# A change to a kernel

A Trainium2 kernel in Tile for eight cores. Each change is traced through the code before it is run; then its result is given, and at the end why.

## The inputs

From the reference program:

~~~python
D_MODEL = 1024
BATCH = 1
SEQ = 2048
DEPTH = 1
CHUNK = 64
RET_HEADS = 4
RET_DK = 128
RET_DV = 128
GDN_HEADS = 4
GDN_DK = 128
GDN_DV = 128
CONV_WIDTH = 4
D_FF = 4 * D_MODEL
ROPE_BASE = 10000.0
NORM_EPS = 1e-6
RET_QK_W = RET_HEADS * RET_DK
RET_W = RET_HEADS * RET_DV
GDN_QK_W = GDN_HEADS * GDN_DK
GDN_W = GDN_HEADS * GDN_DV
MIX_W = RET_W + GDN_W
CONV_CH = 2 * GDN_QK_W + GDN_W
D_IN = 2 * RET_QK_W + 2 * RET_W + 2 * GDN_QK_W + 2 * GDN_W + 2 * GDN_HEADS
N_MOD = 6
kernel_name = "hybrid_retention_gdn_adaln_block"
_drawn_inputs = setup_float32
def setup_float32(seed: int = 0) -> dict:
    key = jax.random.key(0)
    ks = jax.random.split(key, 20)
    f32 = jnp.float32
    nrm = lambda k, shape, s: jax.random.normal(k, shape, f32) * s
    dt = jnp.exp(jax.random.uniform(ks[7], (DEPTH, GDN_HEADS), f32, np.log(1e-3), np.log(1e-1)))
    return {
        "x": nrm(ks[0], (BATCH, SEQ, D_MODEL), 1.0),
        "c": nrm(ks[1], (BATCH, D_MODEL), 1.0),
        "ada_w": nrm(ks[2], (DEPTH, D_MODEL, N_MOD * D_MODEL), 0.5 * D_MODEL ** -0.5),
        "ada_b": nrm(ks[3], (DEPTH, N_MOD * D_MODEL), 0.02),
        "norm_mix_w": 1.0 + nrm(ks[4], (DEPTH, D_MODEL), 0.02),
        "w_in": nrm(ks[5], (DEPTH, D_MODEL, D_IN), D_MODEL ** -0.5),
        "conv_w": nrm(ks[6], (DEPTH, CONV_WIDTH, CONV_CH), CONV_WIDTH ** -0.5),
        "a_log": jnp.log(jax.random.uniform(ks[8], (DEPTH, GDN_HEADS), f32, 1.0, 16.0)),
        "dt_bias": dt + jnp.log(-jnp.expm1(-dt)),
        "ret_norm_w": 1.0 + nrm(ks[9], (DEPTH, RET_W), 0.02),
        "gdn_norm_w": 1.0 + nrm(ks[10], (DEPTH, GDN_DV), 0.02),
        "w_out": nrm(ks[11], (DEPTH, MIX_W, D_MODEL), MIX_W ** -0.5),
        "norm_mlp_w": 1.0 + nrm(ks[12], (DEPTH, D_MODEL), 0.02),
        "w_ff1": nrm(ks[13], (DEPTH, D_MODEL, D_FF), D_MODEL ** -0.5),
        "w_ff2": nrm(ks[14], (DEPTH, D_FF, D_MODEL), D_FF ** -0.5),
        "norm_final_w": 1.0 + nrm(ks[15], (D_MODEL,), 0.02),
    }
def setup_float32(seed=0):
    import zlib
    import numpy as np
    out = dict(_drawn_inputs(seed))
    spreads = {}
    factors = {'norm_mix_w': 8.0,
     'a_log': 2.884,
     'ret_norm_w': 28.47,
     'gdn_norm_w': 27.304,
     'norm_mlp_w': 21.592,
     'norm_final_w': 7.884}
    for name, (base, spread) in spreads.items():
        noise = np.random.default_rng([zlib.crc32(name.encode()), seed]).standard_normal(out[name].shape)
        drawn = base * np.exp(spread * noise) if base else spread * noise
        out[name] = __import__('jax').numpy.asarray(drawn.astype(out[name].dtype))
    for name, factor in factors.items():
        out[name] = (out[name] * factor).astype(out[name].dtype)
    return out
def setup_inputs():
    return {k: jnp.asarray(v).astype(jnp.bfloat16) for k, v in setup_float32(0).items()}
~~~

## The kernel

This version passes the check below.

~~~python
import numpy as np
import ml_dtypes
from concourse import mybir
import concourse.bass as bass
from concourse.libnrt import ArmIdentity
from concourse.kernels.custom_comms.operand import get_peer_info
ACT = mybir.ActivationFunctionType
ALU = mybir.AluOpType
BF = mybir.dt.bfloat16
F32 = mybir.dt.float32
GROUPS = [list(range(8))]
NPBF = ml_dtypes.bfloat16
EPS = 1e-6
def input_shard_spec():
    return {}
def _consts():
    P = 128
    i = np.arange(P)
    tri = (i[:, None] <= i[None, :]).astype(np.float32)
    lev = np.zeros((P, 7, P), np.float32)
    for s in range(7):
        b = 1 << s
        a, c = i[:, None], i[None, :]
        blk = (a // (2 * b) == c // (2 * b)) & (a % (2 * b) >= b) & (c % (2 * b) < b)
        lev[:, s, :] = np.where(blk, -1.0, 0.0) + np.eye(P)
    gam = 1.0 - 2.0 ** (-5.0 - np.arange(4))
    lg = np.log(gam)
    rm = np.zeros((P, 4, 384), np.float64)
    t = np.arange(256)
    for st in range(2):
        s = st * 128 + i
        d = t[None, :] - s[:, None]
        same = (t[None, :] // 64) == (s[:, None] // 64)
        ok = same | (d > 0)
        for h in range(4):
            m = np.where(ok, np.exp(lg[h] * np.abs(d)), 0.0) * 128 ** -0.5
            if st == 0:
                rm[:, h, 0:256] = m
            else:
                rm[:, h, 256:384] = m[:, 128:256]
    qd = np.exp(lg[:, None] * (t[None, :] + 1.0))
    qd = np.broadcast_to(qd[None], (P, 4, 256))
    kd = np.exp(lg[None, None, :] * (255.0 - (np.arange(2)[None, :, None] * 128 + i[:, None, None]))) * 128 ** -0.5
    inv = 10000.0 ** (-np.arange(0, 128, 2, dtype=np.float32) / 128)
    ang = np.arange(2048, dtype=np.float32)[:, None] * inv[None, :].astype(np.float32)
    cs = np.stack([np.cos(ang), np.cos(ang), -np.sin(ang), np.sin(ang)], 1).reshape(2048, 256)
    pc = np.zeros((8, 2), np.float32)
    pc[:, 0] = np.exp(lg * 256.0)[np.arange(8) // 2]
    pc[:, 1] = (np.arange(8) > 0)
    neg = np.where(i[:, None] < i[None, :], 0.0, -3.0e38)
    f32c = np.concatenate([tri, neg, kd.reshape(P, 8)], 1)
    return dict(
        ident=np.eye(P, dtype=np.float32).astype(NPBF), f32c=f32c.astype(np.float32),
        lev=lev.astype(NPBF), rm=rm.astype(NPBF),
        qd=np.ascontiguousarray(qd).astype(NPBF),
        cs=cs.astype(NPBF), pc=pc)
def kernel(tc, ins, outs):
    nc = tc.nc
    E = mybir.EngineType
    with tc.manual_schedule(engines={E.PE, E.DVE, E.Activation, E.SP}):
        _body(tc, nc, ins, outs)
def _body(tc, nc, ins, outs):
    P = 128
    C = _consts()
    cd = {k: nc.inline_tensor(np.ascontiguousarray(v), name="cst_" + k) for k, v in C.items()}
    pid = nc.partition_id()
    x_d = ins["x"][0]
    w_in = ins["w_in"][0].rearrange("(k p) c -> p k c", p=P)
    w_o = ins["w_out"][0].rearrange("(k p) c -> p k c", p=P)
    w_1 = ins["w_ff1"][0].rearrange("(k p) c -> p k c", p=P)
    w_2 = ins["w_ff2"][0].rearrange("(k p) c -> p k c", p=P)
    out = outs[0][0]
    sbc = tc.sbuf_pool(name="sb", bufs=1)
    sb = sbc.__enter__()
    wpc = tc.sbuf_pool(name="wp", bufs=6)
    wp = wpc.__enter__()
    ppc = tc.psum_pool(name="ps", bufs=1)
    pp = ppc.__enter__()
    mxc = tc.sbuf_pool(name="mx", bufs=1)
    cur = [mxc.__enter__()]
    share = dict(wada="a4", sq="a4", xn="b4", R="b4", UW="c4", xh="d2", decT="d2",
                 xnh="e2", QgT="e2", VT="f2", QeT="f2", dg5="h4", eglI="h4", dg6="dg6", UWx="x")
    def T(shape, dt=BF, name=None):
        return sb.tile(shape, dt, name=name)
    def M(shape, dt=BF, name=None, tag=None, bufs=None):
        return cur[0].tile(shape, dt, name=name, tag=tag or share.get(name, name), bufs=bufs)
    def W(shape, dt=BF, name=None, tag=None, bufs=2):
        return cur[0].tile(shape, dt, name=name, tag=tag or name, bufs=bufs)
    PSB = {"f": 3, "z": 2, "x": 2, "m": 1}
    def PS(tag, shape=(128, 512), dt=F32):
        return pp.tile(list(shape), dt, name="ps" + tag, tag=tag, bufs=PSB[tag])
    mm = nc.tensor.matmul
    tr = nc.tensor.transpose
    V, S, G = nc.vector, nc.scalar, nc.gpsimd
    def bc(ap, n):
        return ap.unsqueeze(2).to_broadcast([ap.shape[0], ap.shape[1], n])
    def bch(ap, n):
        return ap.unsqueeze(1).to_broadcast([ap.shape[0], n, ap.shape[1]])
    S.preload_act_table_set("natural_log_exp_and_others")
    mT = T([P, 8, 256], BF, "mT")
    wz = mT[:, 0, 0:P]
    V.memset(wz, 0.0)
    onesf = T([P, P], F32, "onesf")
    onesb = T([P, 1], BF, "onesb")
    mhalf = T([P, 8], F32, "mhalf")
    phalf = T([P, 8], F32, "phalf")
    epst = T([P, 1], F32, "epst")
    ssx = T([P, 3], F32, "ssx")
    G.memset(epst[:], EPS)
    G.memset(ssx[:], 1.0)
    wada = M([P, 8, 256], BF, "wada")
    adw = ins["ada_w"][0].rearrange("(p k) c -> p k c", k=8)
    cc8 = T([P, 8], BF, "cc8")
    rows = T([58, P], BF, "rows")
    rowsL = T([12, P], BF, "rowsL")
    xs = T([P, 2, 1024], BF, "xs")
    xh = M([3, 1024], BF, "xh")
    prev = x_d.rearrange("(r n) d -> r n d", n=256)
    ident = T([P, P], BF, "ident")
    pc = T([P, 2], F32, "pc")
    wab = T([P, 8, 8], BF, "wab")
    adt = T([P, 2, 4], BF, "adt")
    f32c = T([P, 264], F32, "f32c")
    xd2 = x_d.rearrange("(r n p) d -> r n p d", p=P, n=2)
    adb = ins["ada_b"][0].rearrange("(m c) -> m c", c=P)
    nc.sync.dma_start(out=xs[:, 0], in_=x_d[bass.ds(pid * 256, 128), :])
    nc.sync.dma_start(out=xs[:, 1], in_=x_d[bass.ds(pid * 256 + 128, 128), :])
    nc.sync.dma_start(out=wada[:], in_=adw[:, :, bass.ds(pid * 256, 256)])
    nc.sync.dma_start(out=rows[56:58], in_=adb[bass.ds(pid * 2, 2), :])
    nc.sync.dma_start(out=xh[:], in_=prev[bass.ds((pid + 7) % 8, 1), 253:256, :].rearrange("a n d -> (a n) d"))
    S.dma_start(out=cc8[:], in_=ins["c"][0].rearrange("(p k) -> p k", k=8))
    S.dma_start(out=ident[:], in_=cd["ident"][:, :])
    S.dma_start(out=rows[0:8], in_=ins["norm_mix_w"][0].rearrange("(r p) -> r p", p=P))
    S.dma_start(out=rows[8:56], in_=ins["conv_w"][0].rearrange("w (r p) -> (w r) p", p=P))
    G.memset(mhalf[:], -0.5)
    G.memset(phalf[:], 0.5)
    G.memset(onesb[:], 1.0)
    G.memset(onesf[:], 1.0)
    G.dma_start(out=adt[:, 0], in_=ins["a_log"][0:1, :].to_broadcast([P, 4]))
    G.dma_start(out=adt[:, 1], in_=ins["dt_bias"][0:1, :].to_broadcast([P, 4]))
    G.dma_start(out=rowsL[0:8], in_=ins["norm_mlp_w"][0].rearrange("(r p) -> r p", p=P))
    tri, neg, kdr = f32c[:, 0:128], f32c[:, 128:256], f32c[:, 256:264]
    wt = {}
    def loadw(key, src, after=None):
        t = wp.tile([P, 8, 512], BF, name="wchunk", tag="w")
        if after is not None:
            V.tensor_copy(t[0:1, 0, 0:1], after)
        nc.sync.dma_start(out=t[:], in_=src)
        wt[key] = t
        return t
    def loadin(g, after=None):
        loadw(("in", g), w_in[:, :, g * 512:(g + 1) * 512], after)
    evA = T([P, 8, 2], F32, "evA")
    evB = T([P, 8, 4], F32, "evB")
    rcvG = M([P, 8, 192], BF, "rcvG")
    rcvR = M([P, 8, 64], BF, "rcvR")
    S0 = M([P, 8, P], BF, "S0")
    exc = tc.collective(replica_groups=GROUPS, shared_outs=[evA[:], evB[:], rcvG[:], rcvR[:], S0[:]], sems=5)
    ex = exc.__enter__()
    def gather(dst, src, k):
        inc = ex.remote_dma_broadcast_einops(dst[:], src[:], remote_sem=ex.sems[k], repeat="R p f -> S p R f")
        ex.wait_inc(ex.sems[k], inc, acquire=[dst[:]])
    def a2a(dst, src, k):
        inc = ex.remote_dma_broadcast_einops(dst[:], src[:], remote_sem=ex.sems[k], rearrange="R p S f -> S p R f")
        ex.wait_inc(ex.sems[k], inc, acquire=[dst[:]])
    gkt = wt[("in", 5)] = wp.tile([P, 8, 512], BF, name="wchunk", tag="w")
    nc.sync.dma_start(out=gkt[:, 4:8], in_=w_in[:, 4:8, 5 * 512:6 * 512])
    nc.sync.dma_start(out=gkt[:, 0:2], in_=w_in[:, 0:2, 5 * 512:6 * 512])
    nc.sync.dma_start(out=pc[:], in_=cd["pc"][bass.ds(pid, 1), :].to_broadcast([P, 2]))
    nc.sync.dma_start(out=rowsL[8:12], in_=adb[bass.ds(pid * 4 + 16, 4), :])
    def warm(n):
        ps = PS("z", [P, 4, P])
        for i in range(n):
            mm(ps[:, i % 4], lhsT=wz, rhs=wz, start=True, stop=True)
    junk = T([P, 1024], BF, "junk")
    ce = T([P, 8], F32, "ce")
    S.activation(ce[:], cc8[:], ACT.Exp, scale=-1.0)
    V.tensor_scalar(ce[:], ce[:], 1.0, None, ALU.add)
    V.reciprocal(ce[:], ce[:])
    sc = T([P, 8], BF, "sc")
    V.tensor_tensor(sc[:], cc8[:], ce[:], ALU.mult)
    def ada(wtile, nm, b0, name, tag):
        ps = PS(tag)
        for m in range(nm):
            for k in range(8):
                mm(ps[:, m:m + 1], lhsT=wtile[:, k, m * P:(m + 1) * P], rhs=sc[:, k:k + 1], start=(k == 0), stop=(k == 7))
        mine = T([P, nm], F32, name + "m")
        V.tensor_tensor(mine[:], ps[:, 0:nm], b0, ALU.add)
        return mine
    warm(48)
    S.activation(junk[:], xs[:, 0], ACT.Square, accum_out=ssx[:, 0:1])
    junk2 = M([P, 1024], BF, "junk2", tag="R2")
    V.scalar_tensor_tensor(junk2[:], xs[:, 1], 1.0, xs[:, 1], ALU.mult, ALU.mult, accum_out=ssx[:, 1:2])
    pr = PS("m", [P, 58], BF)
    tr(pr[:], rows[:], ident[0:58, 0:58])
    cols = T([P, 58], F32, "cols")
    V.tensor_copy(cols[:], pr[:])
    colsL = T([P, 12], F32, "colsL")
    hT = M([P, 8, 259], BF, "hT")
    xn = M([P, 2, 1024], BF, "xn")
    xnh = M([3, 1024], BF, "xnh")
    def rstd_act(dst, src, scale):
        S.activation(dst, src, ACT.Ln, scale=scale, bias=epst[0:src.shape[0], 0:1])
        S.activation(dst, dst, ACT.Exp, scale=-0.5)
    rx = T([P, 3], F32, "rx")
    rstd_act(rx[:, 0:2], ssx[:, 0:2], 1.0 / 1024)
    S.activation(junk[0:3], xh[:], ACT.Square, accum_out=ssx[0:3, 2:3])
    rstd_act(rx[0:3, 2:3], ssx[0:3, 2:3], 1.0 / 1024)
    for n in range(2):
        V.tensor_scalar(xn[:, n], xs[:, n], rx[:, n:n + 1], None, ALU.mult)
    warm(20)
    mineA = ada(wada, 2, cols[:, 56:58], "modA", "f")
    V.tensor_copy(gkt[0:1, 2, 0:1], mineA[0:1, 0:1])
    gather(evA, mineA, 0)
    modA = evA[:].rearrange("p r f -> p (r f)")
    nc.sync.dma_start(out=gkt[:, 2:4], in_=w_in[:, 2:4, 5 * 512:6 * 512])
    nc.sync.dma_start(out=wab[:], in_=w_in[:, :, 4096:4104])
    nc.sync.dma_start(out=f32c[:], in_=cd["f32c"][:, :])
    loadin(6)
    lev = M([P, 7, P], BF, "lev")
    nc.sync.dma_start(out=lev[:], in_=cd["lev"][:, :, :])
    wada2 = loadw("ada2", adw[:, :, bass.ds(pid * 512 + 2048, 512)])
    loadin(1)
    cs = T([P, 2, 2, 2, 64], BF, "cs")
    nc.sync.dma_start(out=cs[:].rearrange("p n a b f -> p n (a b f)"), in_=cd["cs"][bass.ds(pid * 256, 256), :].rearrange("(n p) f -> p n f", p=P))
    loadin(2)
    loadin(4)
    qdc = M([P, 4, 256], BF, "qdc")
    nc.sync.dma_start(out=qdc[:], in_=cd["qd"][:, :, :])
    rm = M([P, 4, 384], BF, "rm")
    nc.sync.dma_start(out=rm[:], in_=cd["rm"][:, :, :])
    gdnw = T([P, P], BF, "gdnw")
    nc.sync.dma_start(out=gdnw[:], in_=ins["gdn_norm_w"][0:1, :].to_broadcast([P, P]))
    retw = T([P, 512], BF, "retw")
    nc.sync.dma_start(out=retw[:], in_=ins["ret_norm_w"][0:1, :].to_broadcast([P, 512]))
    nfw = T([P, 1024], BF, "nfw")
    nc.sync.dma_start(out=nfw[:], in_=ins["norm_final_w"][:].unsqueeze(0).to_broadcast([P, 1024]))
    loadin(0)
    for n in range(2):
        loadw(("o", n), w_o[:, :, n * 512:(n + 1) * 512])
    loadin(7)
    loadin(3)
    V.tensor_scalar(xnh[:], xh[:], rx[0:3, 2:3], None, ALU.mult)
    pts = []
    for kk in range(2):
        pts.append(PS("x", [P, 4, 2, P], BF))
    for n in range(2):
        for k in range(8):
            tr(pts[k // 4][:, k % 4, n], xn[:, n, k * P:(k + 1) * P], ident[:])
    pth = PS("z", [P, 8, 4], BF)
    for k in range(8):
        tr(pth[:, k, 0:3], xnh[:, k * P:(k + 1) * P], ident[0:3, 0:3])
    warm(4)
    dg = {}
    for grp, cb in ((5, 4), (6, 8), (4, 0)):
        dg[grp] = M([P, 4, 4, P], BF, "dg%d" % grp)
        for h in range(4):
            for w in range(4):
                r = 8 + w * 12 + cb + h
                G.tensor_scalar(dg[grp][:, h, w], ident[:], cols[:, r:r + 1], 1.0, ALU.mult, ALU.mult)
    scA = T([P, 8], F32, "scA")
    V.scalar_tensor_tensor(scA[:], modA[:, 8:16], 1.0, cols[:, 0:8], ALU.add, ALU.mult)
    shA = modA[:, 0:8]
    def evac(k, eng):
        src = pts[k // 4][:, k % 4].rearrange("p n t -> p (n t)")
        if eng == 0:
            V.tensor_scalar(hT[:, k, 3:259], src, scA[:, k:k + 1], shA[:, k:k + 1], ALU.mult, ALU.add)
        else:
            S.activation(hT[:, k, 3:259], src, ACT.Identity, scale=scA[:, k:k + 1], bias=shA[:, k:k + 1])
    scAh = T([P, 2, 8], F32, "scAh")
    hh0 = T([P, 8, 3], F32, "hh0")
    evac(4, 1)
    V.tensor_scalar(scAh[:, 0], scA[:], pc[:, 1:2], None, ALU.mult)
    V.tensor_scalar(scAh[:, 1], shA, pc[:, 1:2], None, ALU.mult)
    V.tensor_tensor(hh0[:], pth[:, :, 0:3], bc(scAh[:, 0], 3), ALU.mult)
    V.tensor_tensor(hT[:, :, 0:3], hh0[:], bc(scAh[:, 1], 3), ALU.add)
    for k in (0, 5, 1, 6, 2, 7, 3):
        evac(k, k // 4)
    KQT = M([P, 2, 4, 256], BF, "KQT")
    VT = M([P, 4, 256], BF, "VT")
    cdst = {5: KQT[:, 0], 4: KQT[:, 1], 6: VT[:]}
    raws = {}
    def proj_f(grp, h):
        ps = PS("f", [P, 259])
        for i, k in enumerate((4, 0, 5, 1, 6, 2, 7, 3)):
            mm(ps[:], lhsT=wt[("in", grp)][:, k, h * P:(h + 1) * P], rhs=hT[:, k], start=(i == 0), stop=(i == 7))
            yield 108
        raws[(grp, h)] = ps
        if grp != 5:
            rawcp(grp, h)
    def rawcp(grp, h):
        raw = W([P, 259], BF, "raw", bufs=4)
        if grp == 5 or h % 2 == 0:
            V.tensor_copy(raw[:], raws[(grp, h)][:])
        else:
            S.copy(raw[:], raws[(grp, h)][:])
        raws[(grp, h)] = raw
    def conv_f(grp, hp):
        pc2 = PS("f", [P, 2, 256])
        for q in range(2):
            raw = raws.pop((grp, 2 * hp + q))
            for t in range(4):
                mm(pc2[:, q], lhsT=dg[grp][:, 2 * hp + q, t], rhs=raw[:, t:t + 256], start=(t == 0), stop=(t == 3))
                yield 107
        S.activation(cdst[grp][:, 2 * hp:2 * hp + 2], pc2[:], ACT.Silu)
    def run(gen):
        for _ in gen:
            pass
    adf = T([P, 2, 4], F32, "adf")
    V.tensor_copy(adf[:], adt[:])
    S.activation(adf[:, 0], adf[:, 0], ACT.Exp)
    run(proj_f(5, 0))
    rawcp(5, 0)
    pab = PS("m", [P, 2, 8])
    for n in range(2):
        for k in range(8):
            mm(pab[:, n], lhsT=hT[:, k, 3 + n * P:3 + (n + 1) * P], rhs=wab[:, k], start=(k == 0), stop=(k == 7))
    z = T([P, 2, 4], F32, "z")
    prL = PS("z", [P, 12], BF)
    tr(prL[:], rowsL[:], ident[0:12, 0:12])
    V.tensor_copy(colsL[:], prL[:])
    V.tensor_tensor(z[:], pab[:, :, 0:4], bch(adf[:, 1], 2), ALU.add)
    zn = T([P, 2, 4], F32, "zn")
    V.scalar_tensor_tensor(zn[:], z[:], -1.0, z[:], ALU.mult, ALU.min)
    S.activation(zn[:], zn[:], ACT.Exp)
    S.activation(zn[:], zn[:], ACT.Ln, bias=1.0)
    beta = T([P, 2, 4], F32, "beta")
    S.activation(beta[:], pab[:, :, 4:8], ACT.Exp, scale=-1.0)
    run(proj_f(5, 1))
    rawcp(5, 1)
    run(proj_f(5, 2))
    V.tensor_scalar(z[:], z[:], 0.0, None, ALU.max)
    V.scalar_tensor_tensor(z[:], z[:], -1.0, zn[:], ALU.mult, ALU.subtract)
    g = T([P, 2, 4], F32, "g")
    V.tensor_tensor(g[:], z[:], bch(adf[:, 0], 2), ALU.mult)
    g8 = g[:].rearrange("p n h -> p (n h)")
    V.tensor_scalar(beta[:], beta[:], 1.0, None, ALU.add)
    V.reciprocal(beta[:], beta[:])
    rawcp(5, 2)
    run(conv_f(5, 0))
    run(proj_f(5, 3))
    rawcp(5, 3)
    pgc = PS("z", [P, 2, 8])
    mm(pgc[:, 0], lhsT=tri, rhs=g8, start=True, stop=True)
    mm(pgc[:, 1], lhsT=onesf[:], rhs=g8, start=True, stop=True)
    run(conv_f(5, 1))
    prs = []
    for n in range(2):
        pr_ = PS("x", [P, 4, P])
        for h in range(4):
            c8 = n * 4 + h
            mm(pr_[:, h], lhsT=g8[:, c8:c8 + 1].to_broadcast([P, P]), rhs=tri, start=True, stop=True)
        prs.append(pr_)
    gc = T([P, 8], F32, "gc")
    V.tensor_copy(gc[:], pgc[:, 0])
    gl = T([P, 8], F32, "gl")
    V.tensor_copy(gl[:], pgc[:, 1])
    ekd = T([P, 8], F32, "ekd")
    V.tensor_tensor(ekd[:], gl[:], gc[:], ALU.subtract)
    egc = T([P, 8], F32, "egc")
    egl = T([P, 8], F32, "egl")
    decS = M([P, 2, 4, P], BF, "decS")
    decT = M([P, 2, 4, P], BF, "decT")
    E = M([P, 2, 4, P], BF, "E")
    sq = M([P, 2, 4, 256], BF, "sq")
    S.preload_act_table_set("natural_log_exp_and_others")
    for n in range(2):
        V.tensor_tensor(sq[:, 0, 2 * n:2 * n + 2], KQT[:, 0, 2 * n:2 * n + 2], KQT[:, 0, 2 * n:2 * n + 2], ALU.mult)
    for n in range(2):
        df = W([P, 4, P], F32, "df")
        for h in range(4):
            V.scalar_tensor_tensor(df[:, h], prs[n][:, h], gc[:, n * 4 + h:n * 4 + h + 1], neg, ALU.subtract, ALU.min)
        S.activation(decS[:, n], df[:], ACT.Exp)
    S.activation(egc[:], gc[:], ACT.Exp)
    S.activation(egl[:], gl[:], ACT.Exp)
    S.activation(ekd[:], ekd[:], ACT.Exp)
    for n in range(2):
        S.activation(E[:, n], prs[n][:], ACT.Exp)
    S.preload_act_table_set("silu_and_others")
    for n in range(2):
        G.tensor_tensor(decT[:, n], decS[:, n], bch(ident[:], 4), ALU.add)
    rq = T([P, 8], F32, "rq")
    QgT = M([P, 2, 4, P], BF, "QgT")
    R = M([P, 2, 4, 2, P], BF, "R")
    kd = M([P, 2, 4, P], BF, "kd")
    U = M([P, 2, 4, P], BF, "U")
    at = M([P, 2, 4, P], BF, "at")
    nk = T([P, 8], F32, "nk")
    bk = T([P, 8], F32, "bk")
    ssq = T([P, 2, 8], F32, "ssq")
    def sumsq(j, tag):
        ps = PS(tag, [P, 2, 4])
        for n in range(2):
            for h in range(4):
                mm(ps[:, n, h:h + 1], lhsT=sq[:, j, h, n * P:(n + 1) * P], rhs=onesb[:], start=True, stop=True)
        V.tensor_scalar(ssq[:, j], ps[:].rearrange("p a b -> p (a b)"), EPS, None, ALU.add)
    rv = M([P, 2, 4, P], BF, "rv")
    rkn = M([P, 2, 4, P], BF, "rkn")
    RT = {1: M([P, 4, 256], BF, "rkT"), 0: M([P, 4, 256], BF, "rqT")}
    rkT, rqT = RT[1], RT[0]
    qdT = M([P, 4, 256], BF, "qdT")
    pay = M([P, 8, 192], BF, "pay")
    payR = M([P, 8, 64], BF, "payR")
    rat = M([P, 4, 384], BF, "rat")
    gz = M([P, 2, 512], BF, "gz")
    rg = M([P, 2, 512], BF, "rg")
    UW = M([P, 2, 4, 2, P], BF, "UW")
    QeT = M([P, 2, 4, P], BF, "QeT")
    B1 = M([P, 4, P], BF, "B1")
    A1 = M([P, 4, P], BF, "A1")
    A2T = M([P, 4, P], BF, "A2T")
    Qt2 = M([P, 4, P], BF, "Qt2")
    eglI = M([P, 2, 4, P], BF, "eglI")
    gts = {}
    scM = T([P, 8], F32, "scM")
    shM = T([P, 8], F32, "shM")
    mark = {}
    tp = {}
    ros = {}
    def tokproj(grp, n):
        ps = PS("f")
        for k in range(8):
            mm(ps[:], lhsT=hT[:, k, 3 + n * P:3 + (n + 1) * P], rhs=wt[("in", grp)][:, k], start=(k == 0), stop=(k == 7))
            yield 214
        tp[(grp, n)] = ps
    def rotary(grp, n):
        ps = tp.pop((grp, n))
        raw = W([P, 4, 2, 64], BF, "rraw")
        S.copy(raw[:], ps[:].rearrange("p (h a d) -> p h a d", h=4, a=2))
        yield 300
        t1 = W([P, 4, P], BF, "rt1")
        t2 = W([P, 4, 2, 64], BF, "rt2")
        csn = cs[:, n, 0].rearrange("p a f -> p (a f)")
        V.tensor_tensor(t1[:], raw[:].rearrange("p h a d -> p h (a d)"), bch(csn, 4), ALU.mult)
        for a in range(2):
            V.tensor_tensor(t2[:, :, a], raw[:, :, 1 - a], bch(cs[:, n, 1, a], 4), ALU.mult)
        ro = W([P, 4, P], BF, "ro", bufs=3)
        V.tensor_tensor(ro[:], t1[:], t2[:].rearrange("p h a d -> p h (a d)"), ALU.add)
        ros[(grp, n)] = ro
        if grp == 1:
            G.tensor_tensor(rkn[:, n], ro[:], bc(kdr[:, n * 4:n * 4 + 4], P), ALU.mult)
    def rottr(grp, n):
        ro = ros.pop((grp, n))
        pt = PS("f", [P, 4, P], BF)
        for h in range(4):
            tr(pt[:, h], ro[:, h], ident[:])
            yield 54
        S.copy(RT[grp][:, :, n * P:(n + 1) * P], pt[:])
    def mix(*gens):
        gens = list(gens)
        while gens:
            for g_ in list(gens):
                c = next(g_, None)
                if c is None:
                    gens.remove(g_)
                else:
                    yield c
    def vpart():
        yield from proj_f(6, 0)
        yield from proj_f(6, 1)
        yield from proj_f(6, 2)
        yield from conv_f(6, 0)
        yield from proj_f(6, 3)
        for n in range(2):
            s4 = slice(n * 4, n * 4 + 4)
            tk = slice(n * P, (n + 1) * P)
            ptk = PS("f", [P, 4, P], BF)
            for h in range(4):
                tr(ptk[:, h], KQT[:, 0, h, tk], ident[:])
                yield 54
            for h in range(4):
                S.activation(R[:, n, h, 1], ptk[:, h], ACT.Copy, scale=egc[:, n * 4 + h:n * 4 + h + 1])
            V.tensor_tensor(kd[:, n], ptk[:], bc(ekd[:, s4], P), ALU.mult)
            if n == 0:
                yield from conv_f(6, 1)
        mineB = ada(wada2, 4, colsL[:, 8:12], "modB", "m")
        gather(evB, mineB, 1)
        yield 400
        for n in range(2):
            s4 = slice(n * 4, n * 4 + 4)
            tk = slice(n * P, (n + 1) * P)
            ptv = PS("f", [P, 4, P], BF)
            for h in range(4):
                tr(ptv[:, h], VT[:, h, tk], ident[:])
                yield 54
            V.tensor_tensor(R[:, n, :, 0], ptv[:], bc(nk[:, s4], P), ALU.mult)
            yield 200
        mark["v"] = 1
    def gates():
        modB = evB[:].rearrange("p r f -> p (r f)")
        V.scalar_tensor_tensor(scM[:], modB[:, 16:24], 1.0, colsL[:, 0:8], ALU.add, ALU.mult)
        V.tensor_copy(shM[:], modB[:, 8:16])
        mbf = T([P, 32], BF, "mbf")
        V.tensor_copy(mbf[:], modB)
        for j in (0, 24):
            gt = T([P, 1024], BF, "gate%d" % j)
            for hf in range(2):
                ps = PS("f", [P, 4, P])
                for q in range(4):
                    c_ = j + hf * 4 + q
                    mm(ps[:, q], lhsT=mbf[:, c_:c_ + 1].to_broadcast([P, P]), rhs=ident[:], start=True, stop=True)
                    yield 54
                S.copy(gt[:, hf * 512:(hf + 1) * 512], ps[:].rearrange("p a b -> p (a b)"))
                yield 300
            gts[j] = gt
            mark["gates"] = 1
    def gate_wo(n):
        for _ in range(n):
            hf, q = pieces.pop(0)
            wo_ = wt[("o", hf)][:, 2 * q:2 * q + 2]
            V.tensor_tensor(wo_, wo_, bch(gts[0][:, hf * 512:(hf + 1) * 512], 2), ALU.mult)
    pieces = [(hf, q) for hf in range(2) for q in range(4)]
    def filler():
        yield from vpart()
        yield from tokproj(1, 0)
        yield from mix(rotary(1, 0), tokproj(1, 1), gates())
        yield from mix(rotary(1, 1), tokproj(2, 0))
        S.copy(rv[:, 0], tp.pop((2, 0))[:].rearrange("p (h d) -> p h d", h=4))
        yield from rottr(1, 0)
        yield from tokproj(2, 1)
        S.copy(rv[:, 1], tp.pop((2, 1))[:].rearrange("p (h d) -> p h d", h=4))
        yield from rottr(1, 1)
        yield from proj_f(4, 0)
        ps = PS("f", [P, 4, P])
        for h in range(4):
            for n in range(2):
                mm(ps[:, h], lhsT=rkn[:, n, h], rhs=rv[:, n, h], start=(n == 0), stop=(n == 1))
                yield 54
        S.copy(payR[:], ps[:].rearrange("p h (a d) -> p (h a) d", a=2))
        mark["ret"] = 1
        yield from proj_f(4, 1)
        yield from conv_f(4, 0)
        yield from proj_f(4, 2)
        yield from proj_f(4, 3)
        yield from conv_f(4, 1)
        while "uw" not in mark:
            yield None
        yield from tokproj(0, 0)
        for n in range(2):
            G.tensor_tensor(QgT[:, n], KQT[:, 1, :, n * P:(n + 1) * P], E[:, n], ALU.mult)
        G.tensor_tensor(sq[:, 1], KQT[:, 1], KQT[:, 1], ALU.mult)
        def attn(n):
            tk = slice(n * P, (n + 1) * P)
            ps = PS("f", [P, 4, P])
            for h in range(4):
                mm(ps[:, h], lhsT=KQT[:, 0, h, tk], rhs=KQT[:, 1, h, tk], start=True, stop=True)
                yield 54
            V.tensor_tensor(at[:, n], ps[:], decT[:, n], ALU.mult)
        def qeff(n):
            ps = PS("f", [P, 4, P])
            for h in range(4):
                mm(ps[:, h], lhsT=UW[:, n, h, 1], rhs=at[:, n, h], start=True, stop=True)
                yield 54
            V.tensor_tensor(QeT[:, n], QgT[:, n], ps[:], ALU.subtract)
        yield from attn(0)
        yield from rotary(0, 0)
        yield from tokproj(0, 1)
        yield from attn(1)
        yield from rotary(0, 1)
        def gate(grp, dst, w, n):
            yield from tokproj(grp, n)
            S.activation(dst[:, n], tp.pop((grp, n))[:], ACT.Silu)
            dn = dst[:, n] if grp == 3 else dst[:, n].rearrange("p (h d) -> p h d", h=4)
            G.tensor_tensor(dn, dn, w, ALU.mult)
        def rest():
            yield from qeff(0)
            yield from rottr(0, 0)
            yield from qeff(1)
            sumsq(1, "m")
            G.tensor_tensor(rq[:], ssq[:, 1], mhalf[:, 0:8], ALU.pow)
            yield from rottr(0, 1)
            V.tensor_tensor(qdT[:], rqT[:], qdc[:], ALU.mult)
            ps = PS("f", [P, 4, P])
            for h in range(4):
                mm(ps[:, h], lhsT=A1[:, h], rhs=QeT[:, 1, h], start=True, stop=True)
                yield 54
            S.copy(Qt2[:], ps[:])
            for h in range(4):
                ps = PS("f", [P, 384])
                mm(ps[:, 0:256], lhsT=rkT[:, h, 0:P], rhs=rqT[:, h], start=True, stop=True)
                yield 107
                mm(ps[:, 256:384], lhsT=rkT[:, h, P:256], rhs=rqT[:, h, P:256], start=True, stop=True)
                yield 54
                V.tensor_tensor(rat[:, h], ps[:], rm[:, h], ALU.mult)
        def chain(*gens):
            for g_ in gens:
                yield from g_
        gwb = bch(gdnw[:], 4)
        yield from mix(chain(gate(7, gz, gwb, 0), gate(7, gz, gwb, 1)), rest())
        mark["g"] = 1
        for n in range(2):
            yield from gate(3, rg, retw[:], n)
    fgen = filler()
    def fill(ns):
        while ns > 0:
            c = next(fgen, None)
            if c is None:
                return
            ns -= c
    def until(key):
        while key not in mark:
            assert next(fgen, None) is not None, key
    fill(900)
    pk = []
    for n in range(2):
        tk = slice(n * P, (n + 1) * P)
        ps = PS("z", [P, 4, P])
        for h in range(4):
            mm(ps[:, h], lhsT=KQT[:, 0, h, tk], rhs=KQT[:, 0, h, tk], start=True, stop=True)
        pk.append(ps)
    sumsq(0, "m")
    V.reciprocal(bk[:], ssq[:, 0])
    V.tensor_tensor(bk[:], bk[:], beta[:].rearrange("p n h -> p (n h)"), ALU.mult)
    G.tensor_tensor(nk[:], ssq[:, 0], phalf[:, 0:8], ALU.pow)
    for n in range(2):
        for h in range(4):
            V.scalar_tensor_tensor(U[:, n, h], pk[n][:, h], bk[:, n * 4 + h:n * 4 + h + 1], decS[:, n, h], ALU.mult, ALU.mult)
        V.tensor_tensor(U[:, n], U[:, n], bch(ident[:], 4), ALU.add)
    fill(1500)
    for c8 in range(8):
        G.tensor_scalar(eglI[:, c8 // 4, c8 % 4], ident[:], egl[:, c8:c8 + 1], 1.0, ALU.mult, ALU.mult)
    groups = [(0, 0), (0, 1), (1, 0), (1, 1)]
    XX = {}
    Wt = {}
    def zstep(s, gi):
        n, hp = gi
        pz = PS("z", [P, 2, P])
        for q in range(2):
            mm(pz[:, q], lhsT=U[:, n, 2 * hp + q], rhs=ident[:] if s == 0 else XX[gi][1][:, q], start=True, stop=True)
        w = W([P, 2, P], BF, "Wt%d%d" % gi)
        V.tensor_tensor(w[:], pz[:], bch(lev[:, s], 2), ALU.mult)
        Wt[gi] = w
    def xstep(s, gi):
        w = Wt[gi]
        full = 0 < s < 6
        px = PS("x", [P, 2, 2, P])
        for q in range(2):
            mm(px[:, 0, q], lhsT=w[:, q], rhs=ident[:] if s == 0 else XX[gi][0][:, q], start=True, stop=True)
        if full:
            for q in range(2):
                mm(px[:, 1, q], lhsT=XX[gi][0][:, q], rhs=w[:, q], start=True, stop=True)
        xx = W([P, 2, 2, P], BF, "XX%d%d" % gi)
        nx = 2 if full else 1
        S.copy(xx[:, 0:nx], px[:, 0:nx])
        XX[gi] = (xx[:, 0], w if s == 0 else xx[:, 1])
    for s in range(7):
        zstep(s, groups[0])
        zstep(s, groups[1])
        fill(450)
        xstep(s, groups[0])
        zstep(s, groups[2])
        fill(250)
        xstep(s, groups[1])
        zstep(s, groups[3])
        if s >= 4:
            until("gates")
            gate_wo(2)
        fill(250)
        xstep(s, groups[2])
        fill(250)
        xstep(s, groups[3])
    until("v")
    for n in range(2):
        for hp in range(2):
            ps = PS("x", [P, 2, 2, P])
            for q in range(2):
                mm(ps[:, q], lhsT=XX[(n, hp)][0][:, q], rhs=R[:, n, 2 * hp + q], start=True, stop=True)
            for q in range(2):
                h = 2 * hp + q
                if hp == 0:
                    S.activation(UW[:, n, h], ps[:, q], ACT.Copy, scale=bk[:, n * 4 + h:n * 4 + h + 1])
                else:
                    V.tensor_scalar(UW[:, n, h], ps[:, q], bk[:, n * 4 + h:n * 4 + h + 1], None, ALU.mult)
            fill(200)
    mark["uw"] = 1
    pA1 = PS("z", [P, 4, P])
    for h in range(4):
        mm(pA1[:, h], lhsT=kd[:, 0, h], rhs=UW[:, 0, h, 1], start=True, stop=True)
    V.tensor_tensor(A1[:], eglI[:, 0], pA1[:], ALU.subtract)
    fill(200)
    pa = PS("z", [P, 4, P])
    for h in range(4):
        mm(pa[:, h], lhsT=UW[:, 1, h, 1], rhs=kd[:, 1, h], start=True, stop=True)
    V.tensor_tensor(A2T[:], eglI[:, 1], pa[:], ALU.subtract)
    pb1 = PS("x", [P, 4, P])
    for h in range(4):
        mm(pb1[:, h], lhsT=kd[:, 0, h], rhs=UW[:, 0, h, 0], start=True, stop=True)
    S.copy(B1[:], pb1[:])
    fill(600)
    pA = PS("x", [P, 4, P])
    pB = PS("z", [P, 4, P])
    for h in range(4):
        mm(pA[:, h], lhsT=A1[:, h], rhs=A2T[:, h], start=True, stop=True)
    for h in range(4):
        mm(pB[:, h], lhsT=kd[:, 1, h], rhs=UW[:, 1, h, 0], start=True, stop=False)
        mm(pB[:, h], lhsT=A2T[:, h], rhs=B1[:, h], start=False, stop=True)
    pay4 = pay[:].rearrange("p (h a) f -> p h a f", a=2)
    V.tensor_copy(pay4[:, :, 0, 0:P], pA[:])
    V.tensor_copy(pay4[:, :, 1, 0:P], pay4[:, :, 0, 0:P])
    S.copy(pay[:, :, P:192], pB[:].rearrange("p h (a d) -> p (h a) d", a=2))
    a2a(rcvG, pay, 2)
    gate_wo(len(pieces))
    until("ret")
    a2a(rcvR, payR, 3)
    fill(2400)
    St = M([P, 8, P], BF, "St")
    G.memset(St[:, 0], 0.0)
    V.tensor_copy(St[:, 1, 0:64], rcvG[:, 0, P:192])
    for m in range(1, 7):
        ps = PS("m", [P, 64])
        mm(ps[:], lhsT=rcvG[:, m, 0:P], rhs=St[:, m, 0:64], start=True, stop=True)
        V.tensor_tensor(St[:, m + 1, 0:64], ps[:], rcvG[:, m, P:192], ALU.add)
        if m == 1:
            V.tensor_copy(St[:, 1, 64:P], rcvR[:, 0])
        V.scalar_tensor_tensor(St[:, m + 1, 64:P], St[:, m, 64:P], pc[:, 0:1], rcvR[:, m], ALU.mult, ALU.add)
        fill(420)
    a2a(S0, St, 4)
    exc.__exit__(None, None, None)
    until("g")
    x1 = T([P, 2, 1024], F32, "x1")
    sg = T([P, 8], F32, "sg")
    rq2 = T([P, 8], F32, "rq2")
    V.tensor_scalar(rq[:], rq[:], 128 ** -0.5, None, ALU.mult)
    V.scalar_tensor_tensor(rq2[:], rq[:], 1.0 / 128, rq[:], ALU.mult, ALU.mult)
    pog = []
    por = []
    for n in range(2):
        po = PS("x", [P, 4, P])
        for h in range(4):
            mm(po[:, h], lhsT=at[:, n, h], rhs=UW[:, n, h, 0], start=True, stop=False)
            if n == 1:
                mm(po[:, h], lhsT=QeT[:, 1, h], rhs=B1[:, h], start=False, stop=False)
            mm(po[:, h], lhsT=QeT[:, 0, h] if n == 0 else Qt2[:, h], rhs=S0[:, 2 * h:2 * h + 2, 0:64], start=False, stop=True)
        pog.append(po)
        for h in range(4):
            S.activation(junk[:, h * P:(h + 1) * P], po[:, h], ACT.Square, accum_out=sg[:, n * 4 + h:n * 4 + h + 1])
    mv = T([P, 8, 2], F32, "mv")
    rs = T([P, 8], F32, "rsr")
    for n in range(2):
        po = PS("z", [P, 4, P])
        for h in range(4):
            mm(po[:, h], lhsT=rat[:, h, n * P:(n + 1) * P], rhs=rv[:, 0, h], start=True, stop=False)
            if n == 1:
                mm(po[:, h], lhsT=rat[:, h, 256:384], rhs=rv[:, 1, h], start=False, stop=False)
            mm(po[:, h], lhsT=qdT[:, h, n * P:(n + 1) * P], rhs=S0[:, 2 * h:2 * h + 2, 64:P], start=False, stop=True)
        por.append(po)
    for n in range(2):
        st6 = W([P, 4, 6], F32, "st6")
        for h in range(4):
            V.bn_stats(st6[:, h], por[n][:, h])
        if n == 0:
            V.tensor_tensor(sg[:], sg[:], rq2[:], ALU.mult)
            V.tensor_scalar(sg[:], sg[:], EPS, None, ALU.add)
            G.tensor_tensor(sg[:], sg[:], mhalf[:, 0:8], ALU.pow)
        for h in range(4):
            V.bn_aggr(mv[:, n * 4 + h], st6[:, h])
    V.tensor_scalar(rs[:], mv[:, :, 1], EPS, None, ALU.add)
    G.tensor_tensor(rs[:], rs[:], mhalf[:, 0:8], ALU.pow)
    nm = T([P, 8], F32, "nm")
    V.tensor_tensor(sg[:], sg[:], rq[:], ALU.mult)
    fill(1e9)
    gateM = gts[24]
    def mtr(j, n, src, eng):
        pt = PS("f", [P, 4, P], BF)
        for h in range(4):
            tr(pt[:, h], src[:, h], ident[:])
        if eng == 0:
            V.tensor_copy(mT[:, 4 * j:4 * j + 4, n * P:(n + 1) * P], pt[:])
        else:
            S.copy(mT[:, 4 * j:4 * j + 4, n * P:(n + 1) * P], pt[:])
    px1 = {}
    def wout(n, half):
        tk = slice(n * P, (n + 1) * P)
        for c in range(2):
            if half == 0:
                ps = px1[(n, c)] = PS("x" if n == 0 else "fm"[c])
                mm(ps[:], lhsT=ident[:], rhs=xs[:, n, c * 512:(c + 1) * 512], start=True, stop=False)
            ps = px1[(n, c)]
            for k in range(4):
                k = k + 4 * (1 - half)
                mm(ps[:], lhsT=mT[:, k, tk], rhs=wt[("o", c)][:, k], start=False, stop=(half == 1 and k == 3))
    mgs, mrs = [], []
    for n in range(2):
        mg = W([P, 4, P], BF, "mixg")
        for h in range(4):
            c = n * 4 + h
            V.scalar_tensor_tensor(mg[:, h], pog[n][:, h], sg[:, c:c + 1], gz[:, n, h * P:(h + 1) * P], ALU.mult, ALU.mult)
        mgs.append(mg)
    V.scalar_tensor_tensor(nm[:], mv[:, :, 0], -1.0, rs[:], ALU.mult, ALU.mult)
    mtr(1, 0, mgs[0], 1)
    mtr(1, 1, mgs[1], 1)
    for n in range(2):
        mr = W([P, 4, P], BF, "mixr")
        for h in range(4):
            c = n * 4 + h
            if n == 0:
                S.activation(mr[:, h], por[n][:, h], ACT.Identity, scale=rs[:, c:c + 1], bias=nm[:, c:c + 1])
            else:
                V.tensor_scalar(mr[:, h], por[n][:, h], mv[:, c, 0:1], rs[:, c:c + 1], ALU.subtract, ALU.mult)
        mrs.append(mr)
    for n in range(2):
        V.tensor_tensor(mrs[n][:], mrs[n][:], rg[:, n].rearrange("p (h d) -> p h d", h=4), ALU.mult)
    S.preload_act_table_set("natural_log_exp_and_others")
    wout(0, 0)
    mtr(0, 0, mrs[0], 1)
    wout(0, 1)
    mtr(0, 1, mrs[1], 0)
    wout(1, 0)
    h2T = T([P, 8, 256], BF, "h2T")
    def norm2a(n):
        ss1 = W([P, 2], F32, "ss1")
        for c in range(2):
            S.activation(junk[:, c * 512:(c + 1) * 512], px1[(n, c)][:], ACT.Square, accum_out=ss1[:, c:c + 1])
        r1 = W([P, 1], F32, "r1")
        V.tensor_tensor(r1[:], ss1[:, 0:1], ss1[:, 1:2], ALU.add)
        rstd_act(r1[:], r1[:], 1.0 / 1024)
        xn1 = W([P, 1024], BF, "xn1")
        V.tensor_scalar(xn1[:, 0:512], px1[(n, 0)][:], r1[:, 0:1], None, ALU.mult)
        S.activation(xn1[:, 512:1024], px1[(n, 1)][:], ACT.Copy, scale=r1[:, 0:1])
        return xn1
    def norm2c(n):
        for c in range(2):
            V.tensor_copy(x1[:, n, c * 512:(c + 1) * 512], px1[(n, c)][:])
    def norm2b(n, xn1):
        tk = slice(n * P, (n + 1) * P)
        for half in range(2):
            pt = PS("z", [P, 4, P], BF)
            for k in range(4):
                kk = half * 4 + k
                tr(pt[:, k], xn1[:, kk * P:(kk + 1) * P], ident[:])
            for k in range(4):
                kk = half * 4 + k
                if half == 0:
                    V.tensor_scalar(h2T[:, kk, tk], pt[:, k], scM[:, kk:kk + 1], shM[:, kk:kk + 1], ALU.mult, ALU.add)
                else:
                    S.activation(h2T[:, kk, tk], pt[:, k], ACT.Identity, scale=scM[:, kk:kk + 1], bias=shM[:, kk:kk + 1])
    xa = norm2a(0)
    norm2b(0, xa)
    norm2c(0)
    wout(1, 1)
    for n in range(8):
        loadw(("f1", n), w_1[:, :, n * 512:(n + 1) * 512])
    def ff1(f, ps, t0, t1):
        for j in range(2):
            ff = f * 2 + j
            for i, k in enumerate((0, 4, 1, 5, 2, 6, 3, 7)):
                mm(ps[:, j, t0:t1], lhsT=wt[("f1", ff // 4)][:, k, (ff % 4) * P:(ff % 4 + 1) * P], rhs=h2T[:, k, t0:t1], start=(i == 0), stop=(i == 7))
    xb = norm2a(1)
    tags = ["f", "x", "x", "f", "z", "f", "z", "m"]
    first = {}
    for f in range(4):
        first[f] = PS(tags[f], [P, 2, 256])
        ff1(f, first[f], 0, P)
    norm2b(1, xb)
    norm2c(1)
    mxc.__exit__(None, None, None)
    ffc = tc.sbuf_pool(name="ff", bufs=1, reuse_waits="tile")
    cur[0] = ffc.__enter__()
    f2 = []
    for n in range(8):
        t = M([P, 4, 1024], BF, "f2_%d" % n)
        nc.sync.dma_start(out=t[:], in_=w_2[:, n * 4:(n + 1) * 4, :])
        f2.append(t)
    aT = M([P, 32, 256], BF, "aT")
    def act1(f, ps):
        ra = W([P, 2, 256], BF, "ra", bufs=3)
        S.activation(ra[:], ps[:], ACT.Relu)
        V.tensor_tensor(aT[:, 2 * f:2 * f + 2], ra[:], ra[:], ALU.mult)
    for f in range(16):
        if f in first:
            ps = first[f]
            ff1(f, ps, P, 256)
        else:
            ps = PS(tags[f % 8], [P, 2, 256])
            ff1(f, ps, 0, 256)
        act1(f, ps)
        if f >= 8:
            V.tensor_tensor(f2[f - 8][:], f2[f - 8][:], bch(gateM[:], 4), ALU.mult)
    gas = []
    for n in range(2):
        for hf in range(2):
            ga = wp.tile([P, 8, 512], BF, name="ga", tag="w")
            gas.append(ga)
    oxc = tc.collective(replica_groups=GROUPS, shared_outs=[ga[:] for ga in gas], sems=4)
    ox = oxc.__enter__()
    yos = []
    for n in range(2):
        tk = slice(n * P, (n + 1) * P)
        cut = [0, 512, 1024] if n == 0 else [0, 512, 896, 1024]
        segs = list(zip(cut[:-1], cut[1:]))
        yy = [PS("f")[:, 0:b - a] for a, b in segs]
        order = [(k, c) for k in range(32) for c in range(2)] if n == 0 else [(k, c) for c in range(3) for k in range(32)]
        for k, c in order:
            mm(yy[c], lhsT=aT[:, k, tk], rhs=f2[k // 4][:, k % 4, cut[c]:cut[c + 1]], start=(k == 0), stop=(k == 31))
        yw = W([P, 1024], F32, "yw", bufs=1)
        x2 = W([P, 1024], F32, "x2", bufs=1)
        ss2 = W([P, 3], F32, "ss2")
        part = W([P, 1], F32, "part")
        r2 = W([P, 1], F32, "r2")
        for c, (a, b) in enumerate(segs):
            V.tensor_tensor(x2[:, a:b], yy[c], x1[:, n, a:b], ALU.add)
            S.activation(junk[:, a:b], x2[:, a:b], ACT.Square, accum_out=ss2[:, c:c + 1])
            V.tensor_tensor(yw[:, a:b], x2[:, a:b], nfw[:, a:b], ALU.mult)
            if c == 0:
                V.tensor_scalar(part[:], ss2[:, 0:1], 1.0 / 1024, EPS, ALU.mult, ALU.add)
            elif c < len(segs) - 1:
                V.scalar_tensor_tensor(part[:], ss2[:, c:c + 1], 1.0 / 1024, part[:], ALU.mult, ALU.add)
        S.activation(r2[:], ss2[:, len(segs) - 1:len(segs)], ACT.Ln, scale=1.0 / 1024, bias=part[:, 0:1])
        S.activation(r2[:], r2[:], ACT.Exp, scale=-0.5)
        yo = M([P, 1024], BF, "yo%d" % n)
        V.tensor_scalar(yo[:, 0:512], yw[:, 0:512], r2[:, 0:1], None, ALU.mult)
        S.activation(yo[:, 768:1024], yw[:, 768:1024], ACT.Copy, scale=r2[:, 0:1])
        V.tensor_scalar(yo[:, 512:768], yw[:, 512:768], r2[:, 0:1], None, ALU.mult)
        yos.append(yo)
    place = {a.logical: a.pa for a in (ArmIdentity(k, n=128) for k in range(128))}
    for arm in tc.SwitchCoreId([mybir.EngineType.Pool, mybir.EngineType.SP], n=128):
        rank = arm.logical % 8
        root = place[arm.logical - rank]
        total = sum(get_peer_info(place[arm.logical - rank + r], root).peer_dma_mask.bit_count() for r in range(8))
        peer = get_peer_info(arm.pa, root)
        for q in range(4):
            ox.remote_dma(gas[q][:, rank], yos[q // 2][:, (q % 2) * 512:(q % 2 + 1) * 512], remote_sem=ox.sems[q],
                          pid=root.pnc, routing_id=root.rid, dma_engine_mask=peer.peer_dma_mask)
        if rank == 0:
            for q in range(4):
                ox.wait_inc(ox.sems[q], total, acquire=[gas[q][:]])
            for q in range(4):
                cs_ = slice((q % 2) * 512, (q % 2 + 1) * 512)
                nc.sync.dma_start(out=out.rearrange("(r n p) d -> n p r d", p=P, n=2)[q // 2][:, :, cs_], in_=gas[q][:])
    oxc.__exit__(None, None, None)
    ffc.__exit__(None, None, None)
    ppc.__exit__(None, None, None)
    wpc.__exit__(None, None, None)
    sbc.__exit__(None, None, None)
~~~

## The check

Each version is built for the chip and then run in the instruction-level simulator with its race detector on. The run must end, and the outputs must be finite and agree with the reference within bounds. A version can fail by a data race, a semaphore race, a deadlock, NaN or inf, wrong values, a read of memory that it has not written, or a refusal by the build. The simulator fills memory that was never written with NaN and refuses most reads of bytes that still belong to an earlier tile. Tile gives a tile its slot at its first write; tiles of one tag take their slots in the order in which the code first writes them, while other ready work may be reordered; a deadlock over slots is found when the kernel is built.

## Change 1, to the kernel above

~~~diff
--- before.py
+++ after.py
@@ -187,7 +187,7 @@
         mine = T([P, nm], F32, name + "m")
         V.tensor_tensor(mine[:], ps[:, 0:nm], b0, ALU.add)
         return mine
-    warm(48)
+    warm(64)
     S.activation(junk[:], xs[:, 0], ACT.Square, accum_out=ssx[:, 0:1])
     junk2 = M([P, 1024], BF, "junk2", tag="R2")
     V.scalar_tensor_tensor(junk2[:], xs[:, 1], 1.0, xs[:, 1], ALU.mult, ALU.mult, accum_out=ssx[:, 1:2])
@@ -208,7 +208,6 @@
     rstd_act(rx[0:3, 2:3], ssx[0:3, 2:3], 1.0 / 1024)
     for n in range(2):
         V.tensor_scalar(xn[:, n], xs[:, n], rx[:, n:n + 1], None, ALU.mult)
-    warm(20)
     mineA = ada(wada, 2, cols[:, 56:58], "modA", "f")
     V.tensor_copy(gkt[0:1, 2, 0:1], mineA[0:1, 0:1])
     gather(evA, mineA, 0)
@@ -252,7 +251,7 @@
         tr(pth[:, k, 0:3], xnh[:, k * P:(k + 1) * P], ident[0:3, 0:3])
     warm(4)
     dg = {}
-    for grp, cb in ((5, 4), (6, 8), (4, 0)):
+    for grp, cb in ((5, 4), (6, 8)):
         dg[grp] = M([P, 4, 4, P], BF, "dg%d" % grp)
         for h in range(4):
             for w in range(4):
@@ -303,6 +302,14 @@
                 mm(pc2[:, q], lhsT=dg[grp][:, 2 * hp + q, t], rhs=raw[:, t:t + 256], start=(t == 0), stop=(t == 3))
                 yield 107
         S.activation(cdst[grp][:, 2 * hp:2 * hp + 2], pc2[:], ACT.Silu)
+    def conv_q(h):
+        raw = raws.pop((4, h))
+        acc = W([P, 256], F32, "acc")
+        G.tensor_scalar(acc[:], raw[:, 0:256], cols[:, 8 + h:9 + h], None, ALU.mult)
+        for t in range(1, 4):
+            r = 8 + t * 12 + h
+            G.scalar_tensor_tensor(acc[:], raw[:, t:t + 256], cols[:, r:r + 1], acc[:], ALU.mult, ALU.add)
+        return acc
     def run(gen):
         for _ in gen:
             pass
@@ -446,14 +453,18 @@
             tr(pt[:, h], ro[:, h], ident[:])
             yield 54
         S.copy(RT[grp][:, :, n * P:(n + 1) * P], pt[:])
-    def mix(*gens):
+    def mix(*gens, n=None):
         gens = list(gens)
+        n = list(n or [1] * len(gens))
         while gens:
-            for g_ in list(gens):
-                c = next(g_, None)
-                if c is None:
-                    gens.remove(g_)
-                else:
+            for g_, m_ in list(zip(gens, n)):
+                for _ in range(m_):
+                    c = next(g_, None)
+                    if c is None:
+                        i_ = gens.index(g_)
+                        gens.pop(i_)
+                        n.pop(i_)
+                        break
                     yield c
     def vpart():
         yield from proj_f(6, 0)
@@ -512,15 +523,22 @@
     pieces = [(hf, q) for hf in range(2) for q in range(4)]
     def filler():
         yield from vpart()
+        acc = {}
+        for h in range(4):
+            yield from proj_f(4, h)
+            if h > 1:
+                S.activation(cdst[4][:, h - 2], acc[h - 2][:], ACT.Silu)
+            acc[h] = conv_q(h)
         yield from tokproj(1, 0)
         yield from mix(rotary(1, 0), tokproj(1, 1), gates())
         yield from mix(rotary(1, 1), tokproj(2, 0))
+        for h in range(2, 4):
+            S.activation(cdst[4][:, h], acc[h][:], ACT.Silu)
         S.copy(rv[:, 0], tp.pop((2, 0))[:].rearrange("p (h d) -> p h d", h=4))
         yield from rottr(1, 0)
         yield from tokproj(2, 1)
         S.copy(rv[:, 1], tp.pop((2, 1))[:].rearrange("p (h d) -> p h d", h=4))
         yield from rottr(1, 1)
-        yield from proj_f(4, 0)
         ps = PS("f", [P, 4, P])
         for h in range(4):
             for n in range(2):
@@ -528,11 +546,6 @@
                 yield 54
         S.copy(payR[:], ps[:].rearrange("p h (a d) -> p (h a) d", a=2))
         mark["ret"] = 1
-        yield from proj_f(4, 1)
-        yield from conv_f(4, 0)
-        yield from proj_f(4, 2)
-        yield from proj_f(4, 3)
-        yield from conv_f(4, 1)
         while "uw" not in mark:
             yield None
         yield from tokproj(0, 0)
@@ -586,7 +599,7 @@
             for g_ in gens:
                 yield from g_
         gwb = bch(gdnw[:], 4)
-        yield from mix(chain(gate(7, gz, gwb, 0), gate(7, gz, gwb, 1)), rest())
+        yield from mix(chain(gate(7, gz, gwb, 0), gate(7, gz, gwb, 1)), rest(), n=(1, 2))
         mark["g"] = 1
         for n in range(2):
             yield from gate(3, rg, retw[:], n)
@@ -613,10 +626,11 @@
     V.tensor_tensor(bk[:], bk[:], beta[:].rearrange("p n h -> p (n h)"), ALU.mult)
     G.tensor_tensor(nk[:], ssq[:, 0], phalf[:, 0:8], ALU.pow)
     for n in range(2):
-        for h in range(4):
-            V.scalar_tensor_tensor(U[:, n, h], pk[n][:, h], bk[:, n * 4 + h:n * 4 + h + 1], decS[:, n, h], ALU.mult, ALU.mult)
-        V.tensor_tensor(U[:, n], U[:, n], bch(ident[:], 4), ALU.add)
-    fill(1500)
+        for hp in range(2):
+            for h in (2 * hp, 2 * hp + 1):
+                V.scalar_tensor_tensor(U[:, n, h], pk[n][:, h], bk[:, n * 4 + h:n * 4 + h + 1], decS[:, n, h], ALU.mult, ALU.mult)
+            V.tensor_tensor(U[:, n, 2 * hp:2 * hp + 2], U[:, n, 2 * hp:2 * hp + 2], bch(ident[:], 2), ALU.add)
+    fill(2000)
     for c8 in range(8):
         G.tensor_scalar(eglI[:, c8 // 4, c8 % 4], ident[:], egl[:, c8:c8 + 1], 1.0, ALU.mult, ALU.mult)
     groups = [(0, 0), (0, 1), (1, 0), (1, 1)]
@@ -800,9 +814,9 @@
         mrs.append(mr)
     for n in range(2):
         V.tensor_tensor(mrs[n][:], mrs[n][:], rg[:, n].rearrange("p (h d) -> p h d", h=4), ALU.mult)
-    S.preload_act_table_set("natural_log_exp_and_others")
     wout(0, 0)
     mtr(0, 0, mrs[0], 1)
+    S.preload_act_table_set("natural_log_exp_and_others")
     wout(0, 1)
     mtr(0, 1, mrs[1], 0)
     wout(1, 0)
@@ -821,13 +835,19 @@
     def norm2c(n):
         for c in range(2):
             V.tensor_copy(x1[:, n, c * 512:(c + 1) * 512], px1[(n, c)][:])
-    def norm2b(n, xn1):
+    def norm2b(n, xn1, then=None):
         tk = slice(n * P, (n + 1) * P)
+        pt2 = []
         for half in range(2):
             pt = PS("z", [P, 4, P], BF)
             for k in range(4):
                 kk = half * 4 + k
                 tr(pt[:, k], xn1[:, kk * P:(kk + 1) * P], ident[:])
+            pt2.append(pt)
+        if then is not None:
+            then()
+        for half in range(2):
+            pt = pt2[half]
             for k in range(4):
                 kk = half * 4 + k
                 if half == 0:
@@ -848,10 +868,13 @@
     xb = norm2a(1)
     tags = ["f", "x", "x", "f", "z", "f", "z", "m"]
     first = {}
-    for f in range(4):
+    for f in range(3):
         first[f] = PS(tags[f], [P, 2, 256])
         ff1(f, first[f], 0, P)
-    norm2b(1, xb)
+    def unit3():
+        first[3] = PS(tags[3], [P, 2, 256])
+        ff1(3, first[3], 0, P)
+    norm2b(1, xb, unit3)
     norm2c(1)
     mxc.__exit__(None, None, None)
     ffc = tc.sbuf_pool(name="ff", bufs=1, reuse_waits="tile")
@@ -916,17 +939,20 @@
     for arm in tc.SwitchCoreId([mybir.EngineType.Pool, mybir.EngineType.SP], n=128):
         rank = arm.logical % 8
         root = place[arm.logical - rank]
-        total = sum(get_peer_info(place[arm.logical - rank + r], root).peer_dma_mask.bit_count() for r in range(8))
+        total = sum(get_peer_info(place[arm.logical - rank + r], root).peer_dma_mask.bit_count() for r in range(1, 8))
         peer = get_peer_info(arm.pa, root)
-        for q in range(4):
+        for q in range(4 if rank else 0):
             ox.remote_dma(gas[q][:, rank], yos[q // 2][:, (q % 2) * 512:(q % 2 + 1) * 512], remote_sem=ox.sems[q],
                           pid=root.pnc, routing_id=root.rid, dma_engine_mask=peer.peer_dma_mask)
         if rank == 0:
+            ox.wait_entry_barrier(synchronizes=[ga[:] for ga in gas])
             for q in range(4):
                 ox.wait_inc(ox.sems[q], total, acquire=[gas[q][:]])
             for q in range(4):
+                if q % 2 == 0:
+                    nc.sync.dma_start(out=out[q * 64:q * 64 + P, :], in_=yos[q // 2][:])
                 cs_ = slice((q % 2) * 512, (q % 2 + 1) * 512)
-                nc.sync.dma_start(out=out.rearrange("(r n p) d -> n p r d", p=P, n=2)[q // 2][:, :, cs_], in_=gas[q][:])
+                nc.sync.dma_start(out=out.rearrange("(r n p) d -> n p r d", p=P, n=2)[q // 2][:, 1:8, cs_], in_=gas[q][:, 1:8])
     oxc.__exit__(None, None, None)
     ffc.__exit__(None, None, None)
     ppc.__exit__(None, None, None)
~~~

### Trace

1. The hunks in order.
- `warm(48)` becomes `warm(64)` and `warm(20)` goes: PSUM tag "z" only.
- The dg loop drops group 4: one 4 KiB tile goes.
- `conv_q(h)` is new: Pool, SBUF tag "acc", 2 slots of [P,256] F32.
- `mix` gains per-generator counts `n`.
- `filler`: group 4's projections and conv move ahead of `tokproj(1, 0)`, and the last mix runs with `n=(1, 2)`.
- U is built per head pair, and `fill(1500)` becomes `fill(2000)`.
- One table preload moves past `mtr(0, 0, ...)`.
- `norm2b` takes `then`: both "z" transposes come first, then `unit3`, then the evacuations.
- The output gather: rank 0 sends nothing, `total` counts r=1..7, there is an explicit `wait_entry_barrier`, and rank 0's `yos` go straight to `out`.

2. Warm. Each call writes one "z" tile that nothing reads: 64 matmuls over `ps[:, i % 4]`. Nothing reads the deleted call's tile, so no later read depends on it. `wz` is still set by the memset of mT.

3. Does anything still read `dg[4]`? `conv_f` indexes `dg[grp]`, and it is now called only with 5 and 6. `cdst[4]` is `KQT[:, 1]` and stays. The space falls by 4 KiB and rises by 2 KiB for acc.

4. conv_q taps. For h=0 the columns are 8, then 20, 32, 44; for h=3 they are 11, 23, 35, 47. The old diagonals used `8 + w * 12 + 0 + h`, the same columns. The windows `raw[:, t:t + 256]` for t=3 end at 259, the tile's width. `cols` is copied whole from the transpose of rows long before. Sums are still fp32, and Silu writes `cdst[4][:, h]`, [P,256] to [P,256].

5. Legality on Pool. raw, cols and acc are all SBUF, so the Trainium skill's rule that GpSimd cannot touch PSUM is kept: `proj_f` runs `rawcp(4, h)` first. `G.tensor_scalar` with a pointer scalar already appears in the kernel. `G.scalar_tensor_tensor` is new on this engine, and the Trainium skill does not say whether Pool takes it. bf16 at odd offsets is element-aligned. This remains an open risk; no printed line rejects it.

6. acc slots. acc[0] and acc[1] take the two slots. At h=2 the code emits `S.activation(cdst[4][:, 0], acc[0])` and then conv_q(2) writes the third tile; at h=3 acc[1] is read and then the fourth is written. The last two are read after the mix of rotary(1,1). Can this cycle? acc[2]'s first write waits for the Silu of acc[0], which waits for conv_q(0) on Pool, which needs only raw 0 and cols. Nothing in that chain waits on acc[2]. The four raw slots are free once `conv_f(6, 1)`, inside vpart, has read its pair.

7. Does a fill overrun a producer? `fill(900)` covers proj_f(6,0) at 864 and one step more. `nk` is written before `fill(2000)`, and vpart reaches its `nk` read only after about 6000, so the reader is emitted later. `until("gates")` at s=4 may advance through group 4, tokproj(1,0) and the mix; none of these yields None. "ret" is set before the `while "uw"` loop, so `until("ret")` does not assert.

8. KQT[:,1] readers. attn, QgT and `sq[:, 1]` sit after the "uw" loop, and all four Silu writes precede it. The pk matmuls read only KQT[:, 0].

9. Weight slots. Six "w" slots hold in5, in6, ada2, in1, in2, in4. in4 is now finished before in1. The later loads in0, o0, o1, in7, in3 wait for tiles used earlier in PE order; in0 needs in5's slot, and o1 at the latest needs ada2's. `gate_wo` runs after "gates", by which time the ada2 matmuls are emitted. No wait points at later PE work.

10. mix with counts. With n=(1,2), one step of the gate chain alternates with two of `rest`. When a generator ends, `gens.index(g_)` removes it from both lists and breaks; the zip iterates over a copy, and the remaining pair keeps its count. Default calls get ones. Live "f" tiles: one of gate, one of rest, against 3 slots. `A1[:, h]` is read in rest; the first fill after `mark["uw"]` comes after A1's write. `sumsq(1, "m")` has no yield inside, so it cannot split an "m" tile of the St loop.

11. U halves. hp=0 writes heads 0,1 and adds ident over `0:2`; hp=1 does 2,3. `bch(ident[:], 2)` matches [P,2,128].

12. norm2b. Two "z" tiles are live together against 2 slots; the earlier two were evacuated by norm2b(0), emitted before. In `unit3`, first[3] takes "f": px1[(1,0)], first[0], first[3] make 3 of 3, with mtr's tiles already copied. first[1] and first[2] take "x" after `norm2c(0)` has read px1[(0,c)]. Then `ff1(3, ..., 0, P)` reads h2T columns 0 to 127, finished by norm2b(0). PE waits for nothing emitted later. The second half's `start=True` clears bits but not data, as the skill's PSUM page states, so the first half survives.

13. The preload moves past copies only; the Ln/Exp in norm2a still follow it.

14. Final gather. Each sender r=1..7 contributes the bit count of its own `peer_dma_mask`; rank 0 neither sends nor is counted, so `total` matches what arrives. Could rank 0 wait for an increment that never comes? No, the r=0 term went with its send. Unwritten `gas[q][:, 0]` is not read: the DMA takes `[:, 1:8]`.

15. Rank 0's rows: q=0 writes out[0:128] from yos[0], q=2 writes out[128:256] from yos[1]. The gathered DMAs write r=1..7, rows 256 and up, so there is no overlap. These yos reads are Tile accesses on SP, ordered after the DVE and ACT writes. With no send on rank 0, the added `wait_entry_barrier` supplies the entry wait; its body is not printed, but its argument names all four gas tiles.

16. No fault follows from the printed lines. The riskiest new access is the Pool read of raw into acc, closed by rawcp's SBUF copy and the two-slot order; the residual doubts are Pool's `scalar_tensor_tensor` and the barrier call. The forecast is a pass, with a build refusal as the next likeliest end.

Verdict before the run: it passes the check (chance of passing: 75 in 100).

### Result

The version was refused by the build.

~~~text
ValueError: I-913: Engine Pool is invalid for TensorScalarPtr instruction. Must be DVE. A scalar_tensor_tensor runs only on the Vector engine (DVE), and the compiler refuses the program. Use nc.vector.scalar_tensor_tensor
~~~

## Why change 1 failed

Another version passed the same check. Against the failing version:

~~~diff
--- before.py
+++ after.py
@@ -308,7 +308,9 @@
         G.tensor_scalar(acc[:], raw[:, 0:256], cols[:, 8 + h:9 + h], None, ALU.mult)
         for t in range(1, 4):
             r = 8 + t * 12 + h
-            G.scalar_tensor_tensor(acc[:], raw[:, t:t + 256], cols[:, r:r + 1], acc[:], ALU.mult, ALU.add)
+            tap = W([P, 256], F32, "tap")
+            G.tensor_scalar(tap[:], raw[:, t:t + 256], cols[:, r:r + 1], None, ALU.mult)
+            G.tensor_tensor(acc[:], acc[:], tap[:], ALU.add)
         return acc
     def run(gen):
         for _ in gen:
~~~

The cause is one line of the new `conv_q`: `G.scalar_tensor_tensor(acc[:], raw[:, t:t + 256], cols[:, r:r + 1], acc[:], ALU.mult, ALU.add)`. `G` is `nc.gpsimd`, so the line asks Pool for an instruction that the message allows only on DVE. It is emitted for t = 1, 2, 3 in each of four heads, 12 times in all. The engine check needs no values or timing, so the build stops before any run.

The rule comes from the message. The Trainium skill's rule that GpSimd cannot touch PSUM is met, since `raw`, `cols` and `acc` are all in SBUF. The message's name TensorScalarPtr does not condemn pointer scalars on Pool: `G.tensor_scalar` with `cols[:, r:r + 1]` stands in the passing kernel's dg loop.

The repair splits each tap into `G.tensor_scalar(tap[:], ..., None, ALU.mult)` and `G.tensor_tensor(acc[:], acc[:], tap[:], ALU.add)`. The product goes through the fp32 tile `tap` and is then added to `acc`, the same sum of four taps. The forbidden instruction is gone, so this is a cure, at the cost of two [P, 256] F32 slots, 2 KiB per partition.

On a chip. The build refuses this version, so no program exists and nothing reaches a chip.

The trace in hindsight. Step 5 reached the exact line and then let it go: it called `G.scalar_tensor_tensor` "new on this engine" and closed with "no printed line rejects it". A missing prohibition was taken as permission. Step 16 named the call among its "residual doubts", yet the forecast was a pass.

The printed code gave a warning, though not the rule itself. In the kernel before the change every `scalar_tensor_tensor` is issued through `V`, while Pool's compute calls are only `memset`, `tensor_scalar` and `tensor_tensor`. The dg loop and `eglI` even do per-partition scaling on `G`, always through `tensor_scalar`. No example supported the new pairing of engine and instruction.

Step 16 also ranked the Pool access as closed "by rawcp's SBUF copy and the two-slot order". Those settle memory and slots, not whether the engine accepts the instruction. The other doubt named there, `wait_entry_barrier`, remains in the version that passed. The recounted figures in steps 3, 4, 7 and 12 hold.

To carry over. When a change moves arithmetic to Pool, check each instruction against that engine as well as its operands against memory: `scalar_tensor_tensor` builds only on the Vector engine, even with every operand in SBUF and with `tensor_scalar` and `tensor_tensor` accepted on Pool.
